# A change to a kernel

A Trainium2 kernel in raw Bass. Each change is traced through the code before it is run; then its result is given, and at the end why.

## The inputs

From the reference program:

~~~python
D_MODEL = 1024
BATCH = 1
SEQ = 256
DEPTH = 2
N_MEM = 256
EPS = 1e-6
ATTN_HEADS = 8
ATTN_KV_HEADS = 2
ATTN_REP = ATTN_HEADS // ATTN_KV_HEADS
ATTN_HEAD_DIM = 64
ATTN_WIDTH = ATTN_HEADS * ATTN_HEAD_DIM
ATTN_KV_WIDTH = ATTN_KV_HEADS * ATTN_HEAD_DIM
WINDOW = 128
ATTN_BLOCK = 128
S5_WIDTH = 512
S5_GROUP = 16
S5_GROUPS = S5_WIDTH // S5_GROUP
S5_STATE = 64
S5_DT_MIN = 0.001
S5_DT_MAX = 0.1
SSD_INNER = D_MODEL
SSD_HEAD_DIM = 64
SSD_HEADS = SSD_INNER // SSD_HEAD_DIM
SSD_GROUPS = 2
SSD_STATE = 64
SSD_CONV = 4
SSD_CHUNK = 128
SSD_CONV_DIM = SSD_INNER + 2 * SSD_GROUPS * SSD_STATE
N_BRANCH = 3
IN_COLS = ATTN_WIDTH + 2 * ATTN_KV_WIDTH + S5_WIDTH + SSD_INNER + SSD_CONV_DIM + SSD_HEADS + N_BRANCH * D_MODEL
XA_HEADS = 4
XA_HEAD_DIM = 64
XA_WIDTH = XA_HEADS * XA_HEAD_DIM
PEER_HEADS = 8
PEER_KEY_DIM = 256
PEER_N_KEYS = 128
PEER_N_EXPERTS = PEER_N_KEYS * PEER_N_KEYS
PEER_TOPK = 16
PEER_TOKEN_BLOCK = 128
~~~

The reference program's inputs, by name, type and shape:

~~~text
x: float32 [1, 256, 1024]
mem: float32 [1, 256, 1024]
norm_mix: float32 [2, 1024]
w_in: float32 [2, 1024, 6672]
attn_sinks: float32 [2, 8]
s5_lambda_re: float32 [2, 32, 64]
s5_lambda_im: float32 [2, 32, 64]
s5_log_dt: float32 [2, 32]
s5_b_re: float32 [2, 32, 64, 16]
s5_b_im: float32 [2, 32, 64, 16]
s5_c_re: float32 [2, 32, 16, 64]
s5_c_im: float32 [2, 32, 16, 64]
s5_d: float32 [2, 512]
s5_glu_a: float32 [2, 512, 1024]
s5_glu_b: float32 [2, 512, 1024]
ssd_conv_w: float32 [2, 4, 1280]
ssd_conv_b: float32 [2, 1280]
ssd_dt_bias: float32 [2, 16]
ssd_a_log: float32 [2, 16]
ssd_d: float32 [2, 16]
ssd_norm: float32 [2, 1024]
w_attn_out: float32 [2, 512, 1024]
w_ssd_out: float32 [2, 1024, 1024]
w_o: float32 [2, 1024, 1024]
norm_xattn: float32 [2, 1024]
norm_mem: float32 [2, 1024]
xa_wq: float32 [2, 1024, 256]
xa_wkv: float32 [2, 1024, 512]
xa_wo: float32 [2, 256, 1024]
norm_ffn: float32 [2, 1024]
peer_wq: float32 [2, 1024, 2048]
peer_k1: float32 [2, 128, 128]
peer_k2: float32 [2, 128, 128]
peer_u: float32 [2, 16384, 1024]
peer_v: float32 [2, 16384, 1024]
norm_final: float32 [1024]
~~~

## The kernel

This version passes the check below. Parts that the changes do not touch are left out, as marked.

~~~python
from contextlib import ExitStack
import math
import numpy as np
import concourse.bass as bass
from concourse import mybir
from concourse.alu_op_type import AluOpType as ALU
F32, F32R, U32, I32 = mybir.dt.float32, mybir.dt.float32r, mybir.dt.uint32, mybir.dt.int32
ACT = mybir.ActivationFunctionType
AX = mybir.AxisListType
P = 128
D = 1024
SEQ = 256
TT = SEQ // P
KT = D // P
HALF = 512
EPS = 1e-6
HEADS, KVH, REP, HD = 8, 2, 4, 64
# ... lines 18 to 20 left out
PH, TOPK, NKEYS = 8, 16, 128
EXPERTS = NKEYS * NKEYS
MAGIC = 12582912.0
TWO_PI = 6.283185
# ... lines 25 to 37 stand in the diff
_at = 0
for _name, _n in (("lr", 16), ("li", 16), ("ldt", 16), ("bre", 256), ("bim", 256), ("cre", 256), ("cim", 256),
                  ("s5d", 4), ("convw", 40), ("convb", 10), ("g_mix", 8), ("g_x", 8), ("g_mem", 8), ("g_ssd", 8),
# ... lines 41 to 52 left out
class Signal:
    def __init__(self, sem, per, pre=0):
        self.sem, self.per, self.pre = sem, per, pre
    def at(self, layer, k):
        return layer * self.per + (k + self.pre)
def build(nc, depth, x_d, mem_d, units_d, wq_d, par_d, const_d, gffn_d, gfin_d, table_d, memT_d, out_d):
    ctx = ExitStack()
    with ctx:
        def sb(name, shape, dt=F32):
            return ctx.enter_context(nc.sbuf_tensor(name, shape, dt))
        def sig(name, per, pre=0):
            return Signal(ctx.enter_context(nc.semaphore(name)), per, pre)
# ... lines 65 to 68 left out
        ring = sb("ring", [P, RING, UNIT])
        w_hi, w_lo = sb("w_hi", [P, RING, UNIT], F32R), sb("w_lo", [P, RING, UNIT], F32R)
        h_hi, h_lo = sb("h_hi", [P, KT, SEQ], F32R), sb("h_lo", [P, KT, SEQ], F32R)
        b_hi, b_lo = sb("b_hi", [P, KT, SEQ], F32R), sb("b_lo", [P, KT, SEQ], F32R)
# ... lines 73 to 75 left out
        zs = sb("zs", [P, TT, D])
        uT = sb("uT", [P, 4, SEQ])
        gnat = uT[:, :, :].rearrange("p a b -> p (a b)")
        kvx = sb("kvx", [P, 2 * HALF])
# ... lines 80 to 82 left out
        def pr(name):
            return par[:, COLS[name][0]:COLS[name][1]]
        def cut(t, start, *shape):
            n = int(np.prod(shape))
            v = t[:, start:start + n]
            if len(shape) == 2:
                v = v.rearrange("p (a b) -> p a b", b=shape[1])
            if len(shape) == 3:
                v = v.rearrange("p (a b c) -> p a b c", b=shape[1], c=shape[2])
            return v
# ... lines 93 to 97 left out
        qT, kT, vN = cut(arena, 4896, REP, SEQ), cut(arena, 5920, SEQ), cut(arena, 2048, TT, P)
        kxT, vx = cut(kvx, 0, 2, SEQ), cut(kvx, HALF, TT, SEQ)
        Zr, Zi, Cr, Ci = (cut(arena, 512 * i, S5TILES, 32) for i in range(4))
        Zflat = [cut(arena, 512 * i, 4 * P) for i in range(2)]
        xbcT, xbcC = cut(arena, 2304, 10, SEQ + 3), cut(arena, 13824, 10, SEQ)
        bb = cut(arena, 15136, 3, 256)
        S5N = 4 * SEQ
        rot_r, rot_i, tmp1, tmp2 = (cut(arena, 4896 + i * S5N, 4, SEQ) for i in range(4))
# ... lines 106 to 112 stand in the diff
        xdec, bN, s0 = cut(arena, 8192, D), cut(arena, 9216, P), cut(arena, 9344, HALF)
        cbm, ytmp = cut(arena, 9856, 4, P), cut(arena, 10368, D)
        sgate = cut(arena, 8192, 2, HALF)
        mergedT = cut(arena, 11392, KT, SEQ)
        memN = cut(arena, 0, TT, D)
# ... lines 118 to 123 stand in the diff
        sk, skw = cut(gates, 512, 2 * TT, NKEYS), cut(gates, 1024, 2 * TT, NKEYS)
# ... lines 125 to 131 stand in the diff
            _free[0] += n
            assert _free[0] <= 798
            return cut(small, _free[0] - n, *shape)
# ... lines 135 to 144 left out
        layer_base = tiny(1)
# ... lines 146 to 154 left out
        eid = sb("eid", [P, 16])
        idx_next = sb("idx_next", [P, TT, 16], U32)
# ... lines 157 to 162 stand in the diff
        gnat_in = sig("gnat_in", 16)
        unit_in = [sig(f"unit_in{r}", 16 * UNITS // RING) for r in range(RING)]
        wq_in = sig("wq_in", 16 * PH)
# ... lines 166 to 169 left out
        xT_full, hT_ready = sig("xT_full", 16, 4), sig("hT_ready", 16, 4)
        hi_ready, lo_ready, unit_used = sig("hi_ready", UNITS), sig("lo_ready", UNITS), sig("unit_used", UNITS)
        proj_free = [sig("proj_free0", 27), sig("proj_free1", 26)]
        score_full, score_read = sig("score_full", 4), sig("score_read", 1)
# ... lines 174 to 180 stand in the diff
        bb_ready, frames_ready = sig("bb_ready", 1), sig("frames_ready", 1)
        zT_full, zT_ready = sig("zT_full", 2), sig("zT_ready", 2)
# ... lines 183 to 199 left out
        wq_hi, wq_lo = sig("wq_hi", PH), sig("wq_lo", PH)
        qh_full, qh_ready = sig("qh_full", PH), sig("qh_ready", PH)
        sk_full, sk_ready = sig("sk_full", PH), sig("sk_ready", PH)
# ... lines 203 to 212 left out
        def _(sp):
            sp.dma_start(par[:, :], par_d[0]).then_inc(par_in.sem, 16)
            sp.dma_start(arena[:, 0:TT * D].rearrange("p (t d) -> p t d", t=TT),
                         mem_d.rearrange("b (t p) d -> p (b t) d", p=P)).then_inc(mem_in.sem, 16)
            sp.dma_start(x[:, :, :], x_d.rearrange("b (t p) d -> p (b t) d", p=P)).then_inc(x_in.sem, 16)
# ... lines 218 to 229 stand in the diff
                        unit_in[n % RING].sem, 16)
                    if n == U_SSD:
                        sp.wait_ge(xn_ready.sem, xn_ready.at(L, 4))
                        sp.dma_start(gnat, gffn_d[L].partition_broadcast(P)).then_inc(gnat_in.sem, 16)
                        sp.dma_start(wq, wq_d[L * PH].rearrange("p (k c) -> p k c", k=TT)).then_inc(wq_in.sem, 16)
                with sp.Fori(1, PH) as h:
# ... lines 236 to 241 stand in the diff
            sp.dma_start(gnat, gfin_d.partition_broadcast(P)).then_inc(gnat_in.sem, 16)
            sp.wait_ge(xn_ready.sem, xn_ready.at(depth, 2))
            sp.dma_start(out_d.rearrange("b (t p) d -> p (b t) d", p=P), xn[:, :, :]).then_inc(out_done.sem, 16)
            sp.wait_ge(out_done.sem, 16)
            for n in range(RING):
                sp.wait_ge(unit_in[n].sem, unit_in[n].per * depth + 16)
            sp.wait_ge(par_in.sem, 16 * (depth + 1))
        @block.gpsimd
        def _(pool):
# ... lines 251 to 262 left out
            def into_tiles(dst, src, scale):
                for g in range(2):
                    last = nc.gpsimd.tensor_scalar(
# ... lines 266 to 268 left out
            with pool.Fori(0, depth) as L:
                def weights_lo(n0, n1):
                    for n in range(n0, n1):
# ... lines 272 to 296 stand in the diff
        @block.tensor
        def _(pe):
            wq_h, wq_l = (t[:, 0:2, :].rearrange("p a b -> p (a b)") for t in (w_hi, w_lo))
            def product(out, a, b, start, stop):
                nc.tensor.matmul(out, a[0], b[0], start=start, stop=False)
                nc.tensor.matmul(out, a[0], b[1], start=False, stop=False)
                return nc.tensor.matmul(out, a[1], b[0], start=False, stop=stop)
            def transposes(xn_at, full):
                for tt in range(TT):
                    pe.wait_ge(xn_ready.sem, xn_at(tt + 1))
                    for half in range(2):
                        for i in range(4):
# ... lines 309 to 316 stand in the diff
                    for kt in range(KT):
                        q = slice(kt * SEQ + half * P, kt * SEQ + (half + 1) * P)
                        m = product(PJ[0][:, half * SEQ:(half + 1) * SEQ], (wq_h[:, q], wq_l[:, q]),
# ... lines 320 to 322 left out
                for tt in range(TT):
                    for half in range(2):
                        r = 2 * tt + half
# ... lines 326 to 332 stand in the diff
                        pe.wait_ge(diag_ready.sem, diag_ready.at(L, h * (TT * TOPK) + (n + 1)))
                        for half in range(2):
                            m = nc.tensor.matmul(M[2 * tt + half][:, :], diag[:, k % 4, :],
# ... lines 336 to 377 stand in the diff
                    columns_T(J_QKVUX + n, U_QKVUX + 2 * n, hT)
# ... lines 379 to 386 stand in the diff
                        m = nc.tensor.matmul(M[G][:, j * P:(j + 1) * P], qT[g, j, 0:P], kT[g, 0:P], start=True, stop=True)
# ... lines 388 to 425 left out
                for n in range(6, 8):
                    columns_T(J_QKVUX + n, U_QKVUX + 2 * n, hT)
                s5_outputs(0)
                s5_inputs(2)
# ... lines 430 to 448 stand in the diff
                for G in range(KVH):
# ... lines 450 to 453 left out
                pe.wait_ge(wdt_ready.sem, wdt_ready.at(L, 1))
# ... lines 455 to 588 left out
                transposes(lambda k: xn_ready.at(L, 6 + k), xT_full)
                pe.wait_ge(hT_ready.sem, hT_ready.at(L, 16))
                peer_scores(L, 0)
# ... lines 592 to 598 stand in the diff
            def norm_root(need, done):
                act.wait_ge(ms_ready.sem, need)
                A(root, ms, ACT.Sqrt).then_inc(root_ready.sem, 1)
            def sin_cos(frac, s, c, hs, sign):
# ... lines 603 to 608 left out
                return A(c, hs, ACT.Copy, scale=-2.0, bias=1.0)
# ... lines 610 to 619 stand in the diff
                        if n >= RING:
                            act.wait_ge(unit_used.sem, unit_used.at(L, n - RING + 1))
                        A(w_hi[:, n % RING, :], ring[:, n % RING, :], ACT.Copy).then_inc(hi_ready.sem, 1)
                        made[0] = n + 1
                def evac(j, out, func=ACT.Copy, **kw):
                    weights_hi(UNITS_OF_JOB[j] + 3)
                    act.wait_ge(unit_used.sem, unit_used.at(L, UNITS_OF_JOB[j]))
                    n = out.shape
# ... lines 628 to 634 stand in the diff
                    act.drain()
# ... lines 636 to 638 left out
                    A(turn, phi, ACT.Copy, bias=MAGIC).then_inc(phi_ready.sem, 1)
                def trig(c):
                    act.wait_ge(frac_ready.sem, frac_ready.at(L, c + 1))
                    if c >= 2:
                        act.wait_ge(state_ready.sem, state_ready.at(L, c - 1))
# ... lines 644 to 659 stand in the diff
                trig(1)
                turns(2)
                for tt in range(TT):
                    act.wait_ge(max_ready.sem, max_ready.at(L, tt + 1))
                    s = (sc0, sc1)[tt]
# ... lines 665 to 679 stand in the diff
                A(b_hi[:, 4:8, :], uT[:, :, :], ACT.Gelu_apprx_tanh)
                act.drain()
                A(uT[:, :, :], uT[:, :, :], ACT.Gelu_apprx_tanh).then_inc(ys5_gelu.sem, 1)
                evac(J_Z + 2, zs[:, 0, HALF:D], ACT.Silu)
                evac(J_Z + 3, zs[:, 1, HALF:D], ACT.Silu)
                for G in range(2):
                    act.wait_ge(pT_full.sem, pT_full.at(L, G + 1))
                    A(pT0[:, G * HALF:(G + 1) * HALF], M[2 + G][:, :], ACT.Copy).then_inc(pT_ready.sem, 1)
                act.wait_ge(dt_arg.sem, dt_arg.at(L, 1))
                A(sp_e, sp_a, ACT.Exp, scale=-1.0)
                A(nega, pr("alog"), ACT.Exp).then_inc(dt_exp.sem, 1)
                act.wait_ge(dt_one.sem, dt_one.at(L, 1))
                A(sp_l, sp_d, ACT.Ln).then_inc(dt_log.sem, 1)
                for q in range(4):
                    act.wait_ge(pT_full.sem, pT_full.at(L, 3 + q))
                    A(pT1[:, q // 2, (q % 2) * HALF:(q % 2 + 1) * HALF], M[q][:, :], ACT.Copy).then_inc(pT_ready.sem, 1)
# ... lines 696 to 701 left out
                for c in range(2):
                    for half in range(2):
                        act.wait_ge(xs_full.sem, xs_full.at(L, 2 * c + half + 1))
                        A(xsn[:, c, half * HALF:(half + 1) * HALF], M[2 * c + half][:, :], ACT.Copy).then_inc(xs_ready.sem, 1)
# ... lines 706 to 740 left out
                for tt in range(TT):
                    act.wait_ge(mxx_ready.sem, mxx_ready.at(L, tt + 1))
                    for h in range(XH):
                        A(scx[:, tt, h, :], M[2 * tt + h // 2][:, (h % 2) * SEQ:(h % 2 + 1) * SEQ], ACT.Exp,
                          scale=HD ** -0.5, bias=mxx[:, tt, h:h + 1], accum_out=sumx[:, tt, h:h + 1])
                    A(small[:, 799:800], small[:, 799:800], ACT.Copy).then_inc(expx_ready.sem, 1)
                    act.drain()
                for tt in range(TT):
                    for kb in range(TT):
                        act.wait_ge(pTx_full.sem, pTx_full.at(L, 2 * tt + kb + 1))
                        A(pTx[:, tt, :, :].rearrange("p h k -> p (h k)")[:, kb * HALF:(kb + 1) * HALF],
                          M[(4, 0)[tt] + kb][:, :], ACT.Copy).then_inc(pTx_ready.sem, 1)
                assert made[0] == UNITS
                def peer_hi(h):
                    act.wait_ge(wq_in.sem, wq_in.at(L, h * 16 + 16))
                    A(w_hi[:, 0:2, :], wq, ACT.Copy).then_inc(wq_hi.sem, 1)
                def peer_out(h):
                    act.wait_ge(qh_full.sem, qh_full.at(L, h + 1))
                    A(qh, PJ[0][:, :].rearrange("p (a t) -> p a t", a=2), ACT.Copy).then_inc(qh_ready.sem, 1)
                    act.wait_ge(sk_full.sem, sk_full.at(L, h + 1))
                    A(sk, PJ[1][:, :].rearrange("p (r k) -> p r k", r=4), ACT.Copy).then_inc(sk_ready.sem, 1)
                def peer_exp(h, tt):
                    act.wait_ge(top_ready.sem, top_ready.at(L, h * TT + (tt + 1)))
# ... lines 764 to 769 stand in the diff
                        act.wait_ge(dot_ready.sem, dot_ready.at(L, h * (TT * TOPK) + (n + 1)))
# ... lines 771 to 776 left out
                        A(diag[:, k % 4, :], ident, ACT.Copy, scale=act_w[:, k:k + 1]).then_inc(diag_ready.sem, 1)
                        if k == 12 and more:
# ... lines 779 to 784 stand in the diff
                    peer_out(h + 1)
# ... lines 786 to 789 left out
                act.wait_ge(unit_used.sem, unit_used.at(L, U_XO))
# ... lines 791 to 804 left out
        def _(dve):
            V = nc.vector
            TS, TTn, STT = V.tensor_scalar, V.tensor_tensor, V.scalar_tensor_tensor
            def bc(ap, axis, shape):
                return ap.unsqueeze(axis).to_broadcast(shape)
            def norm_sums(src):
# ... lines 811 to 814 left out
                TS(ms, ssq, 1.0 / D, EPS, ALU.mult, ALU.add).then_inc(ms_ready.sem, 1)
            def norm_rows(src, root_at, gain=None):
# ... lines 817 to 819 left out
                for tt in range(TT):
                    if gain is None:
                        TS(xn[:, tt, :], src[:, tt, :], rstd[:, tt:tt + 1], None, ALU.mult).then_inc(xn_ready.sem, 1)
# ... lines 823 to 825 left out
            def norm(src, root_at, gain=None):
                norm_sums(src)
                norm_rows(src, root_at, gain)
            def cut_in_two(hi, lo, v):
# ... lines 830 to 850 stand in the diff
                dve.drain()
                TS(e_n, e_n, MAGIC, -126.0, ALU.subtract, ALU.max)
# ... lines 853 to 861 left out
                for c in (1 / 720, 1 / 120, 1 / 24, 1 / 6, 0.5, 1.0):
                    dve.drain()
                    STT(e_p, e_p, c, e_f, ALU.add, ALU.mult)
# ... lines 865 to 870 stand in the diff
                TTn(th, pr("li"), dts5, ALU.mult)
                dve.drain()
                TS(th2pi, th, 1.0 / (2 * math.pi), None, ALU.mult)
                dve.drain()
                TS(t16a, th2pi, MAGIC, MAGIC, ALU.add, ALU.subtract)
                dve.drain()
                TTn(ang, th2pi, t16a, ALU.subtract).then_inc(s5_arg.sem, 1)
                exp_exact(mag, la)
# ... lines 879 to 894 stand in the diff
                for half in range(2):
# ... lines 896 to 948 left out
            def publish(L, h, tt):
# ... lines 950 to 953 left out
                V.tensor_copy(idx[:, tt, :], idx_next[:, tt, :]).then_inc(idx_ready.sem, 1)
                dve.drain()
            def query_rest(L, h):
                dve.wait_ge(wq_hi.sem, wq_hi.at(L, h + 1))
                TTn(w_lo[:, 0:TT, :], wq, w_hi[:, 0:TT, :].bitcast(F32), ALU.subtract).then_inc(wq_lo.sem, 1)
            def peer_head(L, h, more, convert):
                for tt in range(TT):
                    for k in range(TOPK):
# ... lines 962 to 968 left out
                        if more and k == 3:
                            if tt == 0:
                                dve.wait_ge(sk_ready.sem, sk_ready.at(L, h + 2))
# ... lines 972 to 978 left out
                            query_rest(L, h + 2)
# ... lines 980 to 985 stand in the diff
                        i = TTn(x[:, tt, c], x[:, tt, c], M[2 * tt + half][:, :], ALU.add)
# ... lines 987 to 989 left out
            with dve.Fori(0, depth) as L:
# ... lines 991 to 993 left out
                def fractions(c):
                    dve.wait_ge(phi_ready.sem, phi_ready.at(L, c + 1))
                    STT(turn, turn, MAGIC, phi, ALU.subtract, ALU.subtract).then_inc(frac_ready.sem, 1)
# ... lines 997 to 1034 left out
                TTn(wdt_lo[:, :], pr("wdt"), wdt_hi[:, :].bitcast(F32), ALU.subtract).then_inc(wdt_ready.sem, 1)
# ... lines 1036 to 1052 left out
                dve.drain()
                for tt in range(TT):
# ... lines 1055 to 1065 stand in the diff
                        ys5_pre.sem, 1)
                for c in range(4):
# ... lines 1068 to 1094 left out
                    if c == 0:
                        for tt in range(TT):
# ... lines 1097 to 1101 left out
                            s = (sc0, sc1)[tt]
                            TTn(s, s, bc(sums[:, tt, :], 2, [P, HEADS, P * (tt + 1)]), ALU.mult).then_inc(p_ready.sem, 1)
# ... lines 1104 to 1111 stand in the diff
                    for c in range(10):
                        src = xbcT[:, c, k:k + SEQ]
# ... lines 1114 to 1122 left out
                def attention_out(tt):
                    dve.wait_ge(o_full.sem, o_full.at(L, tt + 1))
                    ts = slice(tt * P, (tt + 1) * P)
# ... lines 1126 to 1128 left out
                TTn(b_lo[:, 4:8, :], uT[:, :, :], b_hi[:, 4:8, :].bitcast(F32), ALU.subtract).then_inc(ys5_ready.sem, 1)
# ... lines 1130 to 1218 left out
                for i in range(4):
# ... lines 1220 to 1227 left out
                    last = cut_in_two(b_hi[:, 2 * i:2 * i + 2, :], b_lo[:, 2 * i:2 * i + 2, :], m)
# ... lines 1229 to 1252 left out
                for tt in range(TT):
                    dve.wait_ge(ox_full.sem, ox_full.at(L, tt + 1))
                    ts = slice(tt * P, (tt + 1) * P)
# ... lines 1256 to 1299 left out
def lay_out(a, depth):
    f = lambda n: np.asarray(a[n])[:depth]
    w_in = f("w_in")
    L = depth
    def tiles(w):
        l, k, n = w.shape
        return w.reshape(l, k // P, P, n // P, P).transpose(0, 3, 2, 1, 4)
    def by_tiles(w, per):
        t = tiles(w)
        l, n, p, k, c = t.shape
        return t.reshape(l, n // per, per, p, k * c).transpose(0, 1, 3, 2, 4).reshape(l, n // per, P, UNIT)
    def by_rows(w, kts, cols):
        l, k, n = w.shape
        t = w.reshape(l, k // (kts * P), kts, P, n // cols, cols).transpose(0, 4, 1, 3, 2, 5)
        return t.reshape(l, -1, P, UNIT)
    q = w_in[:, :, 0:512].reshape(L, D, KVH, REP, HD).transpose(0, 1, 3, 2, 4).reshape(L, D, 512)
    k, v = w_in[:, :, 512:640], w_in[:, :, 640:768]
    u, z, xbc = w_in[:, :, 768:1280], w_in[:, :, 1280:2304], w_in[:, :, 2304:3584]
    wdt, gat = w_in[:, :, 3584:3600], w_in[:, :, 3600:6672]
    wao = f("w_attn_out").reshape(L, KVH, REP, HD, D).transpose(0, 2, 1, 3, 4).reshape(L, 512, D)
# ... lines 1320 to 1326 stand in the diff
    assert units.shape[1] == UNITS
    units = np.concatenate([units.reshape(L * UNITS, P, UNIT), np.zeros((RING, P, UNIT), np.float32)])
# ... lines 1329 to 1358 left out
def program(nc, arrays, depth):
    aps = [nc.dram_tensor(f"in_{n}", v.shape, F32, kind="ExternalInput").ap() for n, v in arrays.items()]
    out = nc.dram_tensor("out", (1, SEQ, D), F32, kind="ExternalOutput").ap()
    memT_d = nc.dram_tensor("memT_scratch", (P, KT * SEQ), F32, kind="Internal").ap()
# ... lines 1363 to 1372 left out
~~~

## The check

Each version is built for the chip and then run in the instruction-level simulator with its race detector on. The run must end, and the outputs must be finite and agree with the reference within bounds. A version can fail by a data race, a semaphore race, a deadlock, NaN or inf, wrong values, a read of memory that it has not written, or a refusal by the build. The simulator fills memory that was never written with NaN and refuses most reads of bytes that still belong to an earlier tile.

## Change 1, to the kernel above

~~~diff
--- before.py
+++ after.py
@@ -25,13 +25,13 @@
 FAR = 1e30
 UNIT = 1024
 RING = 4
-U_QKVUX, U_XK, U_XV, U_Z, U_GAB, U_ATTN, U_GC, U_GLU, U_SSD, U_WO, U_XQ, U_XO = (
-    0, 20, 22, 24, 32, 48, 52, 60, 68, 76, 84, 86)
+U_XK, U_XV, U_QKVUX, U_Z, U_GAB, U_ATTN, U_GC, U_GLU, U_SSD, U_WO, U_XQ, U_XO = (
+    0, 2, 4, 24, 32, 48, 52, 60, 68, 76, 84, 86)
 UNITS = 88
-J_QKVUX, J_XK, J_XV, J_Z, J_GAB, J_ATTN, J_GC, J_GLU, J_SSD, J_WO, J_XQ, J_XO = (
-    0, 10, 11, 12, 16, 24, 28, 32, 40, 44, 48, 49)
+J_XK, J_XV, J_QKVUX, J_Z, J_GAB, J_ATTN, J_GC, J_GLU, J_SSD, J_WO, J_XQ, J_XO = (
+    0, 1, 2, 12, 16, 24, 28, 32, 40, 44, 48, 49)
 JOBS = 53
-UNITS_OF_JOB = ([2 * n + 2 for n in range(10)] + [22, 24] + [28, 28, 32, 32] + [34 + 2 * n for n in range(8)]
+UNITS_OF_JOB = ([2, 4] + [2 * n + 6 for n in range(10)] + [28, 28, 32, 32] + [34 + 2 * n for n in range(8)]
                 + [49, 50, 51, 52] + [54, 56, 58, 60] + [61 + n for n in range(8)] + [70, 72, 74, 76]
                 + [80, 80, 84, 84] + [86] + [87, 87, 88, 88])
 COLS = {}
@@ -106,7 +106,6 @@
         sn, cs = [cut(arena, 8992 + i * S5N, 4, SEQ) for i in (0, 2)], [cut(arena, 8992 + i * S5N, 4, SEQ) for i in (1, 3)]
         phi, turn = cut(arena, 13088, 4, SEQ), cut(arena, 14112, 4, SEQ)
         xflat = xn[:, :, :].rearrange("p a b -> p (a b)")
-        memT = cut(xflat, 0, KT, SEQ)
         xr_, xi_ = cut(xflat, 0, 4, SEQ), cut(xflat, S5N, 4, SEQ)
         xsn, xdt = cut(arena, 0, TT, D), cut(arena, 2048, TT, D)
         adU, decayE = cut(arena, 4096, SSDH, P), cut(arena, 6144, SSDH, P)
@@ -118,6 +117,7 @@
         memT0 = cut(arena, 2048, KT, SEQ)
         qxT = cut(arena, 0, 2, SEQ)
         scx, pTx = cut(arena, 1024, TT, XH, SEQ), cut(arena, 3072, TT, XH, TT * P)
+        memT = cut(zs[:, :, :].rearrange("p a b -> p (a b)"), 0, KT, SEQ)
         wq = zs[:, :, :].rearrange("p a b -> p (a b)").rearrange("p (k c) -> p k c", k=TT)
         rows = arena[:, :].rearrange("p (s r) -> p s r", s=SLOTS)
         qh = cut(gates, 0, 2, SEQ)
@@ -125,7 +125,6 @@
         cand, candw = cut(gates, 1536, TT, 256), cut(gates, 2048, TT, 256)
         onehot, picked = cut(gates, 2560, 2, 256), cut(gates, 3072, 2, 256)
         diag = cut(gates, 3584, 4, P)
-        junk = cut(kvx, 0, D)
         _free = [0]
         def tiny(*shape):
             n = int(np.prod(shape))
@@ -157,6 +156,7 @@
         idx = sb("idx", [P, TT, 16], U32)
         psum = ctx.enter_context(nc.psum_tensor("psum", [P, 8, HALF], F32))
         PJ, M = [psum[:, i, :] for i in range(2)], [psum[:, i, :] for i in range(2, 8)]
+        junk = psum[:, 6:8, :].rearrange("p a b -> p (a b)")
         const_in = sig("const_in", 0, 0)
         x_in, mem_in = sig("x_in", 0), sig("mem_in", 0)
         par_in = sig("par_in", 16)
@@ -174,7 +174,7 @@
         max_ready, exp_ready, p_ready = sig("max_ready", 2), sig("exp_ready", 2), sig("p_ready", 2)
         pT_full, pT_ready = sig("pT_full", 6), sig("pT_ready", 6)
         o_full, oT_ready = sig("o_full", 2), sig("oT_ready", 2)
-        memT_in, hm_ready, wdt_ready = sig("memT_in", 16), sig("hm_ready", 1), sig("wdt_ready", 1)
+        memT_in, hm_ready, wdt_ready = sig("memT_in", 16), sig("hm_ready", 1, 1), sig("wdt_ready", 1)
         wdt_rounded = sig("wdt_rounded", 1)
         memT_made, memT_out = sig("memT_made", 0), sig("memT_out", 0)
         s5_arg, s5_trig = sig("s5_arg", 1, 1), sig("s5_trig", 1, 1)
@@ -218,12 +218,9 @@
             sp.dma_start(const[:, :], const_d).then_inc(const_in.sem, 16)
             for n in range(RING):
                 sp.dma_start(ring[:, n, :], units_d[n]).then_inc(unit_in[n].sem, 16)
-            sp.wait_ge(memT_made.sem, 1)
+            sp.wait_ge(memT_made.sem, 4)
             sp.dma_start(memT_d.rearrange("p (k t) -> p k t", k=KT), memT0).then_inc(memT_out.sem, 16)
-            sp.wait_ge(memT_out.sem, 16)
             with sp.Fori(0, depth) as L:
-                sp.wait_ge(hT_ready.sem, hT_ready.at(L, 4))
-                sp.dma_start(memT, memT_d.rearrange("p (k t) -> p k t", k=KT)).then_inc(memT_in.sem, 16)
                 for n in range(UNITS):
                     sp.wait_ge(lo_ready.sem, lo_ready.at(L, n + 1))
                     sp.dma_start(ring[:, n % RING, :], units_d[L * UNITS + (n + RING)]).then_inc(
@@ -236,6 +233,9 @@
                     sp.wait_ge(wq_lo.sem, wq_lo.at(L, h))
                     sp.dma_start(wq, wq_d[L * PH + h].rearrange("p (k c) -> p k c", k=TT)).then_inc(
                         wq_in.sem, 16)
+                sp.wait_ge(wq_lo.sem, wq_lo.at(L, PH))
+                sp.wait_ge(memT_out.sem, 16)
+                sp.dma_start(memT, memT_d.rearrange("p (k t) -> p k t", k=KT)).then_inc(memT_in.sem, 16)
                 sp.wait_ge(sk_full.sem, sk_full.at(L, PH))
                 sp.dma_start(par[:, :], par_d[L + 1]).then_inc(par_in.sem, 16)
             sp.wait_ge(hn_ready.sem, depth)
@@ -272,25 +272,25 @@
                         pool.wait_ge(hi_ready.sem, hi_ready.at(L, n + 1))
                         nc.gpsimd.tensor_tensor(w_lo[:, n % RING, :], ring[:, n % RING, :],
                                                 w_hi[:, n % RING, :].bitcast(F32), ALU.subtract).then_inc(lo_ready.sem, 1)
-                weights_lo(0, 2)
+                weights_lo(4, 6)
                 pool.wait_ge(par_in.sem, par_in.at(L, 16))
                 pool.wait_ge(hT_ready.sem, hT_ready.at(L, 4))
                 nc.gpsimd.sem_inc(gather_go.sem, 1)
                 nc.gpsimd.memset(arena[:, 0:2048], 0.0)
                 pool.drain()
-                weights_lo(2, 6)
+                weights_lo(6, 9)
                 pool.drain()
                 into_tiles(Cr, pr("cre"), 1.0)
                 into_tiles(Ci, pr("cim"), -1.0)
                 pool.drain()
-                weights_lo(6, 8)
+                weights_lo(9, 11)
                 pool.wait_ge(bb_ready.sem, bb_ready.at(L, 1))
                 nc.gpsimd.sem_inc(gather_go.sem, 1)
                 pool.drain()
                 into_tiles(Zr, bb[:, 0, :], 1.0)
                 into_tiles(Zi, bb[:, 1, :], 1.0).then_inc(frames_ready.sem, 1)
                 pool.drain()
-                weights_lo(8, UNITS)
+                weights_lo(11, UNITS)
                 gathers(L, 0, True)
                 with pool.Fori(1, PH) as h:
                     gathers(L, h, False)
@@ -309,8 +309,60 @@
                             c = (4 * half + i) * P
                             t = nc.tensor.transpose(M[2 * tt + half][:, i * P:(i + 1) * P], xn[:, tt, c:c + P], ident)
                         t.then_inc(full.sem, 1)
+            def at(s, k):
+                return s.at(0, k)
+            def unit(n):
+                pe.wait_ge(lo_ready.sem, at(lo_ready, n + 1))
+                return w_hi[:, n % RING, :], w_lo[:, n % RING, :]
+            def job(j):
+                if j >= 2:
+                    pe.wait_ge(proj_free[j % 2].sem, at(proj_free[j % 2], j // 2))
+                return PJ[j % 2]
+            def both(t, *at):
+                return tuple(v[at] for v in t)
+            hT, bT = (h_hi, h_lo), (b_hi, b_lo)
+            ALLP = slice(None)
+            def tile_T(out, w, i, kts, src, k0=0):
+                for kt in range(kts):
+                    q = (i * kts + kt) * P
+                    m = product(out, both(w, ALLP, slice(q, q + P)), both(src, ALLP, k0 + kt, ALLP),
+                                kt == 0, kt == kts - 1)
+                return m
+            def columns_T(j, n, src):
+                out = job(j)
+                for i in range(2):
+                    tile_T(out[:, i * SEQ:(i + 1) * SEQ], unit(n + i), 0, KT, src).then_inc(unit_used.sem, 1)
+            def narrow_T(j, n, k0):
+                out, w = job(j), unit(n)
+                for i in range(2):
+                    m = tile_T(out[:, i * SEQ:(i + 1) * SEQ], w, i, 4, bT, k0)
+                m.then_inc(unit_used.sem, 1)
+            def rows_N(banks, n, units, kts, cols, src):
+                for v in range(units):
+                    w = unit(n + v)
+                    for tt in range(TT):
+                        for k in range(kts):
+                            m = product(banks[tt], both(src, ALLP, kts * v + k, slice(tt * P, (tt + 1) * P)),
+                                        both(w, ALLP, slice(k * cols, (k + 1) * cols)),
+                                        v == 0 and k == 0, v == units - 1 and k == kts - 1)
+                    m.then_inc(unit_used.sem, 1)
+            def memory_keys():
+                pe.wait_ge(hm_ready.sem, at(hm_ready, 0))
+                columns_T(J_XK, U_XK, bT)
+            def memory_values():
+                out, halves = job(J_XV), (unit(U_XV), unit(U_XV + 1))
+                for tt in range(TT):
+                    for kt in range(KT):
+                        k = (kt % 4) * SEQ
+                        m = product(out[:, tt * SEQ:(tt + 1) * SEQ], both(bT, ALLP, kt, slice(tt * P, (tt + 1) * P)),
+                                    both(halves[kt // 4], ALLP, slice(k, k + SEQ)), kt == 0, kt == KT - 1)
+                        if tt == TT - 1 and kt % 4 == 3:
+                            m.then_inc(unit_used.sem, 1)
             pe.wait_ge(const_in.sem, 16)
             transposes(lambda k: k, xT_full)
+            memory_keys()
+            memory_values()
+            pe.wait_ge(memT_made.sem, 4)
             def peer_scores(L, h):
                 pe.wait_ge(wq_lo.sem, wq_lo.at(L, h + 1))
                 for half in range(2):
@@ -326,7 +378,7 @@
                         m = nc.tensor.matmul(PJ[1][:, r * NKEYS:(r + 1) * NKEYS], qh[:, half, tt * P:(tt + 1) * P],
                                              pr(("k1", "k2")[half]), start=True, stop=True)
                 m.then_inc(sk_full.sem, 1)
-            def peer_mix(L, h):
+            def peer_mix(L, h, last=False):
                 for tt in range(TT):
                     for k in range(TOPK):
                         n = tt * TOPK + k
@@ -336,42 +388,13 @@
                                                  rows[:, k % SLOTS, D + half * HALF:D + (half + 1) * HALF],
                                                  start=(k == 0), stop=(k == TOPK - 1))
                         m.then_inc(row_used.sem, 1)
+                        if last and n == 13:
+                            memory_keys()
+                        if last and n == 20:
+                            pe.wait_ge(sk_ready.sem, sk_ready.at(L, PH))
+                            memory_values()
             with pe.Fori(0, depth) as L:
-                def unit(n):
-                    pe.wait_ge(lo_ready.sem, lo_ready.at(L, n + 1))
-                    return w_hi[:, n % RING, :], w_lo[:, n % RING, :]
-                def job(j):
-                    if j >= 2:
-                        pe.wait_ge(proj_free[j % 2].sem, proj_free[j % 2].at(L, j // 2))
-                    return PJ[j % 2]
-                def both(t, *at):
-                    return tuple(v[at] for v in t)
-                hT, bT = (h_hi, h_lo), (b_hi, b_lo)
-                ALLP = slice(None)
-                def tile_T(out, w, i, kts, src, k0=0):
-                    for kt in range(kts):
-                        q = (i * kts + kt) * P
-                        m = product(out, both(w, ALLP, slice(q, q + P)), both(src, ALLP, k0 + kt, ALLP),
-                                    kt == 0, kt == kts - 1)
-                    return m
-                def columns_T(j, n, src):
-                    out = job(j)
-                    for i in range(2):
-                        tile_T(out[:, i * SEQ:(i + 1) * SEQ], unit(n + i), 0, KT, src).then_inc(unit_used.sem, 1)
-                def narrow_T(j, n, k0):
-                    out, w = job(j), unit(n)
-                    for i in range(2):
-                        m = tile_T(out[:, i * SEQ:(i + 1) * SEQ], w, i, 4, bT, k0)
-                    m.then_inc(unit_used.sem, 1)
-                def rows_N(banks, n, units, kts, cols, src):
-                    for v in range(units):
-                        w = unit(n + v)
-                        for tt in range(TT):
-                            for k in range(kts):
-                                m = product(banks[tt], both(src, ALLP, kts * v + k, slice(tt * P, (tt + 1) * P)),
-                                            both(w, ALLP, slice(k * cols, (k + 1) * cols)),
-                                            v == 0 and k == 0, v == units - 1 and k == kts - 1)
-                        m.then_inc(unit_used.sem, 1)
+                at = lambda s, k: s.at(L, k)
                 transposes(lambda k: xn_ready.at(L, k), xT_full)
                 pe.wait_ge(hT_ready.sem, hT_ready.at(L, 4))
                 for n in range(2):
@@ -379,8 +402,8 @@
                 out = job(J_QKVUX + 2)
                 tile_T(out[:, 0:SEQ], unit(U_QKVUX + 4), 0, KT, hT).then_inc(unit_used.sem, 1)
                 rows_N([out[:, SEQ + tt * P:SEQ + (tt + 1) * P] for tt in range(TT)], U_QKVUX + 5, 1, KT, P, hT)
-                pe.wait_ge(proj_free[0].sem, proj_free[0].at(L, 2))
-                pe.wait_ge(proj_free[1].sem, proj_free[1].at(L, 1))
+                pe.wait_ge(proj_free[0].sem, proj_free[0].at(L, 3))
+                pe.wait_ge(proj_free[1].sem, proj_free[1].at(L, 2))
                 for G in range(KVH):
                     g = slice(64 * G, 64 * G + 64)
                     for j in range(REP):
@@ -430,19 +453,9 @@
                 for n in range(8, 10):
                     columns_T(J_QKVUX + n, U_QKVUX + 2 * n, hT)
                 s5_outputs(1)
-                pe.wait_ge(hm_ready.sem, hm_ready.at(L, 1))
-                columns_T(J_XK, U_XK, bT)
                 s5_inputs(3)
-                out, halves = job(J_XV), (unit(U_XV), unit(U_XV + 1))
-                for tt in range(TT):
-                    for kt in range(KT):
-                        k = (kt % 4) * SEQ
-                        m = product(out[:, tt * SEQ:(tt + 1) * SEQ], both(bT, ALLP, kt, slice(tt * P, (tt + 1) * P)),
-                                    both(halves[kt // 4], ALLP, slice(k, k + SEQ)), kt == 0, kt == KT - 1)
-                        if tt == TT - 1 and kt % 4 == 3:
-                            m.then_inc(unit_used.sem, 1)
+                rows_N([job(J_Z), job(J_Z + 1)], U_Z, 4, 2, HALF, hT)
                 s5_outputs(2)
-                rows_N([job(J_Z), job(J_Z + 1)], U_Z, 4, 2, HALF, hT)
                 s5_outputs(3)
                 rows_N([job(J_Z + 2), job(J_Z + 3)], U_Z + 4, 4, 2, HALF, hT)
                 pe.wait_ge(p_ready.sem, p_ready.at(L, 1))
@@ -592,7 +605,8 @@
                 with pe.Fori(0, PH - 1) as h:
                     peer_scores(L, h + 1)
                     peer_mix(L, h)
-                peer_mix(L, PH - 1)
+                at = lambda s, k: s.at(L, s.per + k)
+                peer_mix(L, PH - 1, last=True)
         @block.scalar
         def _(act):
             A = nc.scalar.activation
@@ -610,10 +624,26 @@
             def s5_angles(need):
                 act.wait_ge(s5_arg.sem, need)
                 sin_cos(ang, sn16, cs16, hs16, 1.0).then_inc(s5_trig.sem, 1)
+            def memory_hi(n, at):
+                act.wait_ge(unit_in[n].sem, at(unit_in[n], 16))
+                A(w_hi[:, n, :], ring[:, n, :], ACT.Copy).then_inc(hi_ready.sem, 1)
+            def memory_out(j, at):
+                act.wait_ge(unit_used.sem, at(unit_used, UNITS_OF_JOB[j]))
+                A((kxT, vx)[j], PJ[j][:, :].rearrange("p (a b) -> p a b", a=2), ACT.Copy).then_inc(proj_free[j].sem, 1)
+            norm_root(1, 1)
+            for tt in range(TT):
+                for half in range(2):
+                    act.wait_ge(hT_ready.sem, 2 * tt + half + 1)
+                    A(memT0[:, 4 * half:4 * half + 4, tt * P:(tt + 1) * P], M[2 * tt + half][:, :].rearrange(
+                        "p (i t) -> p i t", i=4), ACT.Copy).then_inc(memT_made.sem, 1)
             s5_angles(1)
-            norm_root(1, 1)
+            for n in range(RING):
+                memory_hi(n, lambda s, k: s.at(0, k))
+            for j in (J_XK, J_XV):
+                memory_out(j, lambda s, k: s.at(0, k))
+            act.wait_ge(memT_out.sem, 16)
             with act.Fori(0, depth) as L:
-                made = [0]
+                made = [RING]
                 def weights_hi(upto):
                     for n in range(made[0], min(upto, UNITS)):
                         act.wait_ge(unit_in[n % RING].sem, unit_in[n % RING].at(L, 16 * (n // RING + 1)))
@@ -628,7 +658,7 @@
                     src = PJ[j % 2][:, :] if len(n) == 2 else PJ[j % 2][:, :].rearrange("p (a b) -> p a b", a=n[1])
                     A(out, src, func, **kw).then_inc(proj_free[j % 2].sem, 1)
                 act.wait_ge(par_in.sem, par_in.at(L, 16))
-                weights_hi(RING)
+                weights_hi(2 * RING)
                 norm_root(ms_ready.at(L, 1), 1)
                 A(wdt_hi[:, :], pr("wdt"), ACT.Copy).then_inc(wdt_rounded.sem, 1)
                 def turns(c):
@@ -644,16 +674,16 @@
                     sin_cos(turn, sn[c % 2], cs[c % 2], turn, -1.0).then_inc(trig_ready.sem, 1)
                 turns(0)
                 trig(0)
-                evac(0, qT[:, 0:2, :], scale=HD ** -0.5)
-                evac(1, qT[:, 2:4, :], scale=HD ** -0.5)
-                weights_hi(UNITS_OF_JOB[2] + 3)
-                act.wait_ge(unit_used.sem, unit_used.at(L, UNITS_OF_JOB[2]))
+                evac(J_QKVUX + 0, qT[:, 0:2, :], scale=HD ** -0.5)
+                evac(J_QKVUX + 1, qT[:, 2:4, :], scale=HD ** -0.5)
+                weights_hi(UNITS_OF_JOB[J_QKVUX + 2] + 3)
+                act.wait_ge(unit_used.sem, unit_used.at(L, UNITS_OF_JOB[J_QKVUX + 2]))
                 A(kT, PJ[0][:, 0:SEQ], ACT.Copy)
                 A(vN, PJ[0][:, SEQ:2 * SEQ].rearrange("p (a b) -> p a b", a=TT), ACT.Copy).then_inc(
                     proj_free[0].sem, 1)
                 turns(1)
-                evac(3, uT[:, 0:2, :])
-                evac(4, uT[:, 2:4, :])
+                evac(J_QKVUX + 3, uT[:, 0:2, :])
+                evac(J_QKVUX + 4, uT[:, 2:4, :])
                 for part in range(2):
                     act.wait_ge(zT_full.sem, zT_full.at(L, part + 1))
                     A(Zflat[part], M[part][:, :], ACT.Copy).then_inc(zT_ready.sem, 1)
@@ -665,15 +695,13 @@
                     for h in range(HEADS):
                         A(s[:, h, :], s[:, h, :], ACT.Exp, bias=nmx[:, tt, h:h + 1], accum_out=sums[:, tt, h:h + 1])
                     A(esink[:, tt, :], sinkd[:, tt, :], ACT.Exp).then_inc(exp_ready.sem, 1)
-                    evac(5 + tt, xbcT[:, 2 * tt:2 * tt + 2, 3:3 + SEQ])
-                evac(7, xbcT[:, 4:6, 3:3 + SEQ])
+                    evac(J_QKVUX + 5 + tt, xbcT[:, 2 * tt:2 * tt + 2, 3:3 + SEQ])
+                evac(J_QKVUX + 7, xbcT[:, 4:6, 3:3 + SEQ])
                 trig(2)
                 turns(3)
-                evac(8, xbcT[:, 6:8, 3:3 + SEQ])
-                evac(9, xbcT[:, 8:10, 3:3 + SEQ])
+                evac(J_QKVUX + 8, xbcT[:, 6:8, 3:3 + SEQ])
+                evac(J_QKVUX + 9, xbcT[:, 8:10, 3:3 + SEQ])
                 trig(3)
-                evac(J_XK, kxT)
-                evac(J_XV, vx)
                 evac(J_Z, zs[:, 0, 0:HALF], ACT.Silu)
                 evac(J_Z + 1, zs[:, 1, 0:HALF], ACT.Silu)
                 act.wait_ge(ys5_pre.sem, ys5_pre.at(L, 4))
@@ -764,6 +792,7 @@
                     A(gnext[:, tt, :], gnext[:, tt, :], ACT.Exp, accum_out=psum16[:, tt:tt + 1])
                     A(small[:, 799:800], small[:, 799:800], ACT.Copy).then_inc(topexp_ready.sem, 1)
                     act.drain()
+                at_next = lambda s, k: s.at(L, s.per + k)
                 def peer_weights(h, tt, more, convert):
                     for k in range(TOPK):
                         n = tt * TOPK + k
@@ -779,6 +808,12 @@
                             peer_exp(h + 1, tt)
                         if k == 10 and convert and tt == 0:
                             peer_hi(h + 2)
+                        if not more and n in range(RING):
+                            memory_hi(n, at_next)
+                        if not more and n == 18:
+                            memory_out(J_XK, at_next)
+                        if not more and n == 26:
+                            memory_out(J_XV, at_next)
                     if not more and tt == 0:
                         s5_angles(s5_arg.at(L, 1))
                 def peer_of(h, convert):
@@ -830,21 +865,21 @@
                 V.tensor_copy(hi, v)
                 dve.drain()
                 return TTn(lo, v, hi.bitcast(F32), ALU.subtract)
-            def norm_T(full_at, gain, tiles=range(TT)):
+            def norm_T(full_at, gain, tiles=range(TT), hi=h_hi, lo=h_lo):
                 for tt in tiles:
                     for half in range(2):
                         dve.wait_ge(xT_full.sem, full_at(2 * tt + half + 1))
                         ks, ts = slice(4 * half, 4 * half + 4), slice(tt * P, (tt + 1) * P)
                         src = M[2 * tt + half][:, :].rearrange("p (i t) -> p i t", i=4)
                         if gain is None:
-                            i = cut_in_two(h_hi[:, ks, ts], h_lo[:, ks, ts], src)
+                            i = cut_in_two(hi[:, ks, ts], lo[:, ks, ts], src)
                         else:
-                            TTn(h_hi[:, ks, ts], src, bc(gain[:, ks], 2, [P, 4, P]), ALU.mult)
+                            TTn(hi[:, ks, ts], src, bc(gain[:, ks], 2, [P, 4, P]), ALU.mult)
                             dve.drain()
                             for k in range(4):
                                 kt = 4 * half + k
-                                i = STT(h_lo[:, kt, ts], src[:, k, :], gain[:, kt:kt + 1],
-                                        h_hi[:, kt, ts].bitcast(F32), ALU.mult, ALU.subtract)
+                                i = STT(lo[:, kt, ts], src[:, k, :], gain[:, kt:kt + 1],
+                                        hi[:, kt, ts].bitcast(F32), ALU.mult, ALU.subtract)
                         i.then_inc(hT_ready.sem, 1)
             def exp_exact(out, z):
                 TS(e_n, z, 1.4426950408889634, MAGIC, ALU.mult, ALU.add)
@@ -865,6 +900,9 @@
                 dve.drain()
                 STT(out, e_p, 1.0, e_i[:, :].bitcast(F32), ALU.add, ALU.mult)
                 dve.drain()
+            def memory_lo(n, at):
+                dve.wait_ge(hi_ready.sem, at(hi_ready, n + 1))
+                TTn(w_lo[:, n, :], ring[:, n, :], w_hi[:, n, :].bitcast(F32), ALU.subtract).then_inc(lo_ready.sem, 1)
             def s5_small():
                 exp_exact(dts5, pr("ldt"))
                 TTn(la, pr("lr"), dts5, ALU.mult)
@@ -879,16 +917,14 @@
             V.memset(layer_base, 0.0)
             V.memset(small[:, 798:800], 0.0)
             dve.wait_ge(par_in.sem, 16)
-            s5_small()
             dve.wait_ge(mem_in.sem, 16)
             norm(memN, 1)
-            for tt in range(TT):
-                for half in range(2):
-                    dve.wait_ge(xT_full.sem, 2 * tt + half + 1)
-                    V.tensor_copy(memT0[:, 4 * half:4 * half + 4, tt * P:(tt + 1) * P], M[2 * tt + half][:, :].rearrange(
-                        "p (i t) -> p i t", i=4)).then_inc(hT_ready.sem, 1)
+            norm_T(lambda k: k, pr("g_mem"), hi=b_hi, lo=b_lo)
             dve.drain()
-            V.tensor_copy(eid[:, 3:4], layer_base).then_inc(memT_made.sem, 1)
+            V.tensor_copy(eid[:, 3:4], layer_base).then_inc(hm_ready.sem, 1)
+            s5_small()
+            for n in range(RING):
+                memory_lo(n, lambda s, k: s.at(0, k))
             dve.wait_ge(const_in.sem, 16)
             dve.wait_ge(x_in.sem, 16)
             def routing_halves(h, tt):
@@ -980,6 +1016,17 @@
                         if not more and tt == 0 and k == 3:
                             dve.wait_ge(par_in.sem, par_in.at(L, 32))
                             s5_small()
+                        if not more and tt == 0 and k in range(5, 9):
+                            memory_lo(k - 5, lambda s, i: s.at(L, s.per + i))
+                        if not more and tt == 0 and k == 9:
+                            dve.wait_ge(memT_in.sem, memT_in.at(L, 16))
+                            TTn(memT, memT, bc(pr("g_mem"), 2, [P, KT, SEQ]), ALU.mult)
+                            dve.drain()
+                        if not more and tt == 0 and k == 10:
+                            V.tensor_copy(b_hi[:, :, :], memT)
+                            dve.drain()
+                        if not more and tt == 0 and k == 11:
+                            TTn(b_lo[:, :, :], memT, b_hi[:, :, :].bitcast(F32), ALU.subtract).then_inc(hm_ready.sem, 1)
                     for half in range(2):
                         c = slice(half * HALF, (half + 1) * HALF)
                         dve.wait_ge(row_used.sem, row_used.at(L, h * (TT * TOPK) + (tt + 1) * TOPK))
@@ -1055,11 +1102,6 @@
                     TTn(sinkd[:, tt, :], pr("sinks"), mx[:, tt, :], ALU.subtract)
                     TS(nmx[:, tt, :], mx[:, tt, :], -1.0, None, ALU.mult).then_inc(max_ready.sem, 1)
                 fractions(1)
-                dve.wait_ge(memT_in.sem, memT_in.at(L, 16))
-                TTn(memT, memT, bc(pr("g_mem"), 2, [P, KT, SEQ]), ALU.mult)
-                dve.drain()
-                cut_in_two(b_hi[:, :, :], b_lo[:, :, :], memT).then_inc(hm_ready.sem, 1)
-                dve.drain()
                 def s5_out(c):
                     dve.wait_ge(y_full.sem, y_full.at(L, c + 1))
                     STT(uT[:, c, :], uT[:, c, :], pr("s5d")[:, c:c + 1], M[4 + c % 2][:, 0:SEQ], ALU.mult, ALU.add).then_inc(
@@ -1104,8 +1146,8 @@
                     dve.drain()
                 V.memset(xbcT[:, :, 0:3], 0.0)
                 cw = pr("convw").rearrange("p (c k) -> p c k", k=4)
-                dve.wait_ge(proj_free[1].sem, proj_free[1].at(L, 5))
-                dve.wait_ge(proj_free[0].sem, proj_free[0].at(L, 5))
+                dve.wait_ge(proj_free[1].sem, proj_free[1].at(L, 6))
+                dve.wait_ge(proj_free[0].sem, proj_free[0].at(L, 6))
                 V.tensor_copy(eid[:, 1:2], layer_base)
                 dve.drain()
                 for k in range(4):
@@ -1320,7 +1362,7 @@
     wkv = f("xa_wkv")
     glu = np.stack([by_tiles(f("s5_glu_b"), 2), by_tiles(f("s5_glu_a"), 2)], 2).reshape(L, -1, P, UNIT)
     units = np.concatenate([
-        by_tiles(np.concatenate([q, k, v, u, xbc], 2), 1), by_tiles(wkv[:, :, :256], 1), by_rows(wkv[:, :, 256:], 4, 256),
+        by_tiles(wkv[:, :, :256], 1), by_rows(wkv[:, :, 256:], 4, 256), by_tiles(np.concatenate([q, k, v, u, xbc], 2), 1),
         by_rows(z, 2, 512), by_tiles(gat[:, :, :2 * D], 1), by_tiles(wao, 2), by_tiles(gat[:, :, 2 * D:], 1), glu,
         by_tiles(f("w_ssd_out"), 1), by_rows(f("w_o"), 2, 512), by_tiles(f("xa_wq"), 1), by_rows(f("xa_wo"), 2, 512),
     ], 1)
~~~

### Trace

1. Hunks in order.
- Constants: XK and XV become units 0–3 and jobs 0, 1; QKVUX becomes units 4–23 and jobs 2–11. `lay_out` reorders to match.
- `memT` moves from `xn` to `zs`, the bytes of `wq`. `junk` moves from `kvx` to PSUM banks 6–7, that is M[4] and M[5].
- `hm_ready` gets pre=1. SP waits `memT_made` 4, and reloads `memT` after the last `wq_lo`.
- Pool: `weights_lo` starts at 4, with new splits.
- PE: helpers move above the loop with a rebindable `at`. Memory keys and values run in the prologue and inside the last `peer_mix`.
- PE: score waits become 3 and 2; Z rows move ahead of `s5_outputs(2)`.
- ACT: `memory_hi`, `memory_out`, copies to `memT0`, and `made=[RING]`.
- DVE: prologue reorder, `norm_T` into b, `memory_lo`, and memT work at k=9–11 of the last head; the `proj_free` waits become 6.

2. Unit counts. In the prologue ACT makes hi 1–4, DVE makes lo 1–4, and PE makes used 1–4. A layer then makes units 4–87 (84 increments) plus four at its end, 88 in all. For layer 0's end, `s.at(L, s.per + k)` gives lo_ready 89–92, which follows 4+84. `unit_in[r]` has 16 initially and 22 loads per layer, 352 = per. The end wait for n=0 is 352+16, which the load at n=84 supplies. In the last layer those loads fetch the `RING` zero units appended by `lay_out`, so the address stays in bounds.

3. Can Pool's lo_ready increment 5 pass DVE's increments 1–4, giving a mixed wait? Pool needs hi_ready 5. ACT makes that only after `memory_out(J_XV)`, which waits for `unit_used` 4. PE makes that count after waiting for lo 4. The same chain holds at a layer end, where ACT runs `memory_out(J_XV)` at n=26. In the other direction, DVE reaches the last head long after the unit-87 product has been consumed. The two incrementing engines are separated.

4. Projection counts. Even jobs number 27 and odd jobs 26. Job 0 of the next layer is counted at the end of this one, so layer 0 begins with 1 and 1. Scores need jobs 2, 3 and 4: even 0, 2, 4 gives 3, and odd 1, 3 gives 2, as written. The convolution needs jobs 7–11: odd through 11 gives 6 and even through 10 gives 6, as written. `job(0)` and `job(1)` carry no wait. In the prologue the PJ banks are untouched. At a layer end PJ[1] is protected by `pe.wait_ge(sk_ready.sem, sk_ready.at(L, PH))`. PJ[0] was last the query product, and the later key-score matmul reads `qh`, which ACT copies out of PJ[0]; its `qh_ready` wait falls among left-out lines.

5. Weight slots at the last head. `w_hi[:, 0:2]` last held wq for head 7. ACT passed `qh_full` for head 7 in `peer_out(h + 1)` at h=6, after PE's product, so `memory_hi(0)` cannot overwrite a live operand. DVE writes `w_lo` after hi_ready and inherits that order.

6. Is there a cycle in the last head? ACT at n=0..3 waits for dots 1–4, then makes the four hi. DVE waits for them at k=5..8, after those dots. At k=9 it waits for `memT_in`, which SP issues after `wq_lo` PH, made during head 5. At k=11 it raises `hm_ready`. PE meets `memory_keys` after n=13, whose diagonal needs dot 14, so DVE is already past k=11. DVE's end-of-tt wait for row 16 needs only PE to finish the keys. ACT waits for keys at n=18; PE needs nothing later for them. Values follow n=20 and ACT collects at n=26. Every edge points back.

7. `hm_ready`: the prologue waits `at(0,0)` = 1, and DVE's `eid` copy increments after a drain. Layer 0's end waits 1+0+1 = 2, the second increment.

8. `memT` in `zs`: the last wq readers are `peer_hi` and `query_rest`; `wq_lo` PH covers both, since it follows `wq_hi`. The DRAM source is covered by `memT_out` 16. The new `g_mem` is covered by the wait for `par_in.at(L, 32)` at k=3. In-place multiply, copy and subtract are separated by drains at k=9 and k=10. The next writer, ACT's Z evacuation, comes after its `memory_out(J_XV)`, hence after `hm_ready`.

9. `junk` in PSUM: GpSimd and DMA would be illegal, but the uses are in left-out lines. If DVE writes it as fp32 dot output, the Trainium skill's PSUM page allows a 4-byte VectorE write; the collision hazard is per bank and quadrant. `peer_mix` uses M[0..3] and the scores and memory products use PJ, so no printed peer access meets banks 6–7. Earlier readers (S5, `pTx`) precede the XO result that DVE consumes. `kvx` is thereby free to carry K and V to the next layer.

10. Prologue. DVE reads M[2tt+half] and raises `hT_ready` on its last STT. ACT then copies the same bank, so the two readers do not collide. PE waits for `memT_made` 4 before reusing M. ACT's `act.wait_ge(memT_out.sem, 16)` guards arena 2048–4095 before qkv evacuations; Pool's memset stops at 2047. `s5_small` runs before DVE waits for hi, and ACT reaches `s5_angles` only after the four copies, which DVE has already fed.

11. Pool splits: does `bb_ready` stall a needed unit? Scores need units up to 9, and Pool has done through 10 before that wait. ACT's `evac(J_QKVUX + 1)` makes hi through unit 10 without needing a later lo. No printed cycle appears.

12. Z before `s5_outputs(2)`: unit 27 gets its hi in `evac(J_Z)`, after `trig(3)`. `trig(3)` needs `frac_ready` 4 and `state_ready` 2. `s5_inputs(3)` and `s5_outputs(1)` are already issued, so neither printed requirement names output 2. The old order likewise held XV's second unit, number 23, behind `trig(3)` ahead of `s5_outputs(2)`. The DVE lines between are left out; the dependency shape is carried over.

13. b operands: the prologue and k=10–11 write all of `b_hi` and `b_lo` before the products. The next writer on ACT is the Gelu, after `memory_out`; DVE's attention output follows PE's `o_full`, later on PE than the values.

14. No printed line yields a fault. The riskiest new access is the overwrite of `zs` by the `memT` load, closed by `sp.wait_ge(wq_lo.sem, wq_lo.at(L, PH))`; the remaining risk is a hidden absolute job count or another hidden use of `junk`. The forecast is a pass.

Verdict before the run: it passes the check (chance of passing: 77 in 100).

### Result

The version passed the check.

## Why change 1 passed

A near version failed with a data race:

~~~text
PsumBankConflict: PSUM bank conflict (core 0): Activation READ(psum) and the earlier DVE READ(psum) both use PSUM bank 2, partitions 0-31, and nothing orders them: the earlier instruction is DVE instruction #11 and engine Activation is only synchronized with DVE instructions through #9.
Prior Instruction I-7033 : DVE TensorTensor wait:S[xT_full]>=1 out=[dt.float32r@b_hi_set:[[2048, 128], [256, 4], [1, 128]]] in=[dt.float32@psum_set+1024:[[4096, 128], [1, 512]], dt.float32@par_set+1142:[[1598, 128], [1, 4], [0, 128]]] op=AluOpType.mult 
[cut]
~~~

From that version to this one:

~~~diff
--- before.py
+++ after.py
@@ -634,5 +634,5 @@
             for tt in range(TT):
                 for half in range(2):
-                    act.wait_ge(xT_full.sem, 2 * tt + half + 1)
+                    act.wait_ge(hT_ready.sem, 2 * tt + half + 1)
                     A(memT0[:, 4 * half:4 * half + 4, tt * P:(tt + 1) * P], M[2 * tt + half][:, :].rearrange(
                         "p (i t) -> p i t", i=4), ACT.Copy).then_inc(memT_made.sem, 1)
~~~

The easiest place to break was the prologue, where two engines now read the same transposed bank. DVE's `norm_T(lambda k: k, pr("g_mem"), hi=b_hi, lo=b_lo)` reads `M[2 * tt + half]` to make `b_hi` and `b_lo`, and ACT copies the same bank to `memT0`. Before the change only DVE read it there.

The near version had ACT wait on `xT_full`, which PE raises after the transposes. DVE waits on the same count, so nothing kept the two reads apart. The message names the pair: an Activation read of PSUM bank 2 and DVE instruction I-7033, a multiply that waits `S[xT_full]>=1` and reads `psum_set+1024`. That is element 1024, two banks of 512, which is `M[0]`. Activation was synchronized with DVE only through #9, and the multiply is #11.

The passing line `act.wait_ge(hT_ready.sem, 2 * tt + half + 1)` waits for DVE's last STT on that half, `i.then_inc(hT_ready.sem, 1)`, so DVE has finished with the bank. PE's `pe.wait_ge(memT_made.sem, 4)` then keeps later writes to M behind ACT's copies.

The rule comes from the message; the Trainium skill's PSUM page agrees, counting a ScalarE read with a VectorE read of one bank and quadrant as a collision.

On a chip. No chip run of this version is shown, and a pass in the simulator leaves that open.

The trace in hindsight. Step 10 decided it: `hT_ready` on DVE's last STT, then ACT's copy, then `memT_made` 4 for PE.

No printed line shows a step to be false. Step 2's "The end wait for n=0 is 352+16" follows its sentence on layer 0's end and holds for `memory_hi` there; SP's wait after the loop is a different one, `unit_in[n].per * depth + 16`, which is 720 at depth 2.

Steps 4, 9 and 12 rested partly on left-out lines: the `qh_ready` wait, the uses of `junk`, and the DVE lines around `s5_outputs(2)`. The pass settles for this simulated run that these hide no fault the check catches. Step 14 named the `zs` overwrite as riskiest, while the near run shows the shared bank was the tight spot.

To carry over. When a change gives a PSUM bank a second reading engine, check that the second reader waits for the first reader's completion and not merely for the write, since two reads of one bank and quadrant also collide.
